# A change to a kernel

A Trainium2 kernel in raw Bass. Each change is traced through the code before it is run; then its result is given, and at the end why.

## The inputs

From the reference program:

~~~python
D_MODEL = 1024
BATCH = 1
SEQ = 1024
DEPTH = 1
FOX_HEADS = 8
FOX_HEAD_DIM = 64
FOX_WIDTH = FOX_HEADS * FOX_HEAD_DIM
Q_BLOCK = 128
RWKV_HEADS = 8
RWKV_HEAD_DIM = 64
RWKV_WIDTH = RWKV_HEADS * RWKV_HEAD_DIM
DECAY_LORA = 64
AAA_LORA = 64
GATE_LORA = 128
LN_X_EPS = 64e-5
N_BRANCHES = 2
SHIFT_WIDTH = 3 * RWKV_WIDTH + DECAY_LORA + AAA_LORA + GATE_LORA
IN_SPLITS = [FOX_WIDTH, 2 * FOX_WIDTH, 3 * FOX_WIDTH, 3 * FOX_WIDTH + FOX_HEADS,
             3 * FOX_WIDTH + FOX_HEADS + SHIFT_WIDTH]
D_IN = 3 * FOX_WIDTH + FOX_HEADS + SHIFT_WIDTH + N_BRANCHES * D_MODEL
RWKV_SPLITS = [RWKV_WIDTH, 2 * RWKV_WIDTH, 3 * RWKV_WIDTH, 3 * RWKV_WIDTH + DECAY_LORA,
               3 * RWKV_WIDTH + DECAY_LORA + AAA_LORA]
N_GROUPS = 4
EXPERTS_PER_GROUP = 8
N_EXPERTS = N_GROUPS * EXPERTS_PER_GROUP
TOP_K = 2
D_EXPERT = 512
MOE_BLOCK = 128
NORM_EPS = 1e-6
kernel_name = 'fox_rwkv7_hmoe_adaln_block'
~~~

The reference program's inputs, by name, type and shape:

~~~text
x: float32 [1, 1024, 1024]
c: float32 [1, 1024]
ada_w: float32 [1, 1024, 6144]
ada_b: float32 [1, 6144]
norm1_g: float32 [1, 1024]
w_in: float32 [1, 1024, 5384]
fox_forget_b: float32 [1, 8]
shift_mu: float32 [1, 1792]
rwkv_w0: float32 [1, 512]
rwkv_w2: float32 [1, 64, 512]
rwkv_a0: float32 [1, 512]
rwkv_a2: float32 [1, 64, 512]
rwkv_g2: float32 [1, 128, 512]
rwkv_k_k: float32 [1, 512]
rwkv_k_a: float32 [1, 512]
rwkv_r_k: float32 [1, 8, 64]
ln_x_g: float32 [1, 512]
ln_x_b: float32 [1, 512]
w_out_fox: float32 [1, 512, 1024]
w_out_rwkv: float32 [1, 512, 1024]
w_o: float32 [1, 1024, 1024]
norm2_g: float32 [1, 1024]
router_group_w: float32 [1, 1024, 4]
router_group_b: float32 [1, 4]
router_expert_w: float32 [1, 1024, 32]
router_expert_b: float32 [1, 32]
exp_w1: float32 [1, 32, 1024, 512]
exp_w3: float32 [1, 32, 1024, 512]
exp_w2: float32 [1, 32, 512, 1024]
final_g: float32 [1024]
~~~

## The kernel

This version passes the check below. Parts that the changes do not touch are left out, as marked.

~~~python
from contextlib import ExitStack
import numpy as np
import concourse.bass as bass
from concourse import mybir
F32 = mybir.dt.float32
F32R = mybir.dt.float32r
I32 = mybir.dt.int32
ALU = mybir.AluOpType
ACT = mybir.ActivationFunctionType
AX = mybir.AxisListType
P = 128
D = 1024
S = 1024
TT = S // P
KT = D // P
H = 8
HD = 64
W = H * HD
# ... lines 19 to 21 left out
SHIFT = 3 * W + 2 * LORA + GLORA
COL_V = 2 * W
COL_F = 3 * W
# ... lines 25 to 61 left out
        self.sig, self.ring = sig, ring
# ... lines 63 to 103 left out
        sb = lambda name, shape, dt=F32: ctx.enter_context(nc.sbuf_tensor(name, shape, dt))
# ... lines 105 to 200 left out
        last = nc.tensor.matmul(out, a_lo, b_hi, start=False, stop=(i == n - 1))
    return last
def project(nc, sig, bank, const, keep, ins, dram, weights):
    h_hi, h_lo, c_silu, mod_bc, ring = (keep[n] for n in ("h_hi", "h_lo", "c_silu", "mod_bc", "ring"))
    proj = weights.proj
    with ExitStack() as ctx:
        sb = lambda name, shape, dt=F32: ctx.enter_context(nc.sbuf_tensor(name, shape, dt))
# ... lines 208 to 229 left out
        def _(dve):
# ... lines 231 to 243 left out
            for half in range(2):
# ... lines 245 to 250 left out
                nc.vector.tensor_tensor_scan(ncum[:, half, :], const["ones"][0:H, 0:1].to_broadcast([H, NC5]), f_min[:], ncum[:, 0, NC5 - 1:NC5] if half else 0.0,
# ... lines 252 to 275 left out
        def _(act):
# ... lines 277 to 288 left out
            for half in range(2):
# ... lines 290 to 294 left out
                nc.scalar.activation(f_abs[:], f_abs[:], ACT.Exp, scale=-1.0).then_inc(sig("f_exp"), 1)
# ... lines 296 to 369 left out
def attend(nc, sig, bank, const, keep, ins, dram, ready):
    psum = const["psum"]
    items = [(h, t) for h in range(H) for t in range(TT)]
    with ExitStack() as ctx:
        sb = lambda name, shape, dt=F32: ctx.enter_context(nc.sbuf_tensor(name, shape, dt))
# ... lines 375 to 378 left out
        v_h = sb("v_h", [P, 2, TT, HD])
# ... lines 380 to 383 left out
        o_t = sb("att_o_t", [HD, 2, S])
# ... lines 385 to 390 left out
        def _(sp):
            def store(h):
                sp.wait_ge(sig("o_t"), 2 * (h + 1))
                sp.dma_start(dram["o_fox_t"][h * HD:(h + 1) * HD, :], o_t[:, h % 2, :]).then_inc(sig(f"o_t_out{h % 2}"), 16)
            for h in range(H):
# ... lines 396 to 398 left out
                rows = slice(h * HD, (h + 1) * HD)
                for part in range(2):
                    half = slice(part * HD, (part + 1) * HD)
                    sp.dma_start(q2[half, b, :].bitcast(F32), dram["qk"][0, part, rows, :]).then_inc(sig(f"head_in{b}"), 16)
                    for copy in range(2):
                        sp.dma_start(k2[copy * HD:(copy + 1) * HD, b, part, :].bitcast(F32), dram["qk"][1, part, rows, :]).then_inc(sig(f"head_in{b}"), 16)
# ... lines 405 to 408 left out
                if h == 1:
                    load_recur(sp, sig, ready, ins, dram)
# ... lines 411 to 417 left out
        def _(pool):
# ... lines 419 to 423 left out
            prepare_recur(nc, pool, sig, ready, ins)
        @block.tensor
        def _(pe):
# ... lines 427 to 447 left out
            def mix(n):
# ... lines 449 to 452 left out
                for k in range(t + 1):
                    last = nc.tensor.matmul(bank[6 + t // 4][0:HD, (t % 4) * P:(t % 4 + 1) * P], v_h[:, h % 2, k, :],
# ... lines 455 to 465 left out
        def _(act):
# ... lines 467 to 471 left out
                nc.scalar.activation(probs_t[:, n % 2, 0:cols], psum[:, 4 * NC5:4 * NC5 + cols], ACT.Copy).then_inc(sig("probs_t"), 1)
            for n, (h, t) in enumerate(items):
                act.wait_ge(sig("neg_max"), n + 1)
                if n >= 3:
                    act.wait_ge(sig("flipped"), n - 2)
                cols = (t + 1) * P
                nc.scalar.activation(probs[:, n % 3, 0:cols], logits[:, n % 2, 0:cols], ACT.Exp,
                                     bias=neg_max[:, n:n + 1], accum_out=row_sum[:, n:n + 1]).then_inc(sig("probs"), 1)
                if n >= 1:
                    evacuate(n - 1)
            evacuate(len(items) - 1)
        @block.vector
        def _(dve):
            def scale(n):
                dve.wait_ge(sig("probs"), n + 1)
                nc.vector.reciprocal(row_sum[:, n:n + 1], row_sum[:, n:n + 1]).then_inc(sig("row_scale"), 1)
                dve.wait_ge(sig("row_scale"), n + 1)
                if n >= 2:
                    dve.wait_ge(sig("flipped"), n - 1)
                nc.vector.tensor_scalar(diag[:, n % 2, :], const["ident"][:], row_sum[:, n:n + 1], None, ALU.mult).then_inc(sig("diag"), 1)
            def finish(m):
                h, half = m // 2, m % 2
                dve.wait_ge(sig("mixed"), TT * h + 4 * (half + 1))
                if h >= 2 and half == 0:
                    dve.wait_ge(sig(f"o_t_out{h % 2}"), 16 * (h // 2))
                nc.vector.tensor_copy(o_t[:, h % 2, half * NC5:(half + 1) * NC5], bank[6 + half][0:HD, :]).then_inc(sig("o_t"), 1)
            dve.wait_ge(sig("att_const"), 2)
            for n, (h, t) in enumerate(items):
                cols = (t + 1) * P
                lg = logits[:, n % 2, :]
                dve.wait_ge(sig("scores_full"), n + 1)
                if t == 0:
                    head_here(dve, h)
                if n >= 2:
                    dve.wait_ge(sig("probs"), n - 1)
                nc.vector.scalar_tensor_tensor(out=lg[:, 0:cols], in0=scores(n)[:, 0:cols], scalar=HD ** -0.5,
                                               in1=gate_bias[:, h % 2, 0:cols], op0=ALU.mult, op1=ALU.add).then_inc(sig("scores_read"), 1)
                dve.wait_ge(sig("scores_read"), n + 1)
                nc.vector.tensor_tensor(lg[:, t * P:cols], lg[:, t * P:cols], causal[:], ALU.add).then_inc(sig("masked"), 1)
                dve.wait_ge(sig("masked"), n + 1)
                nc.vector.tensor_reduce(neg_max[:, n:n + 1], lg[:, 0:cols], AX.X, ALU.max, negate=True).then_inc(sig("neg_max"), 1)
                if n >= 1:
                    scale(n - 1)
                if n >= 6 and n % 4 == 2:
                    finish(n // 4 - 1)
            scale(len(items) - 1)
            finish(2 * H - 1)
RECUR_ROWS = ["rwkv_w0", "rwkv_a0", "rwkv_k_k", "rwkv_k_a", "rwkv_r_k", "ln_x_g", "ln_x_b"]
def recur_buffers(nc, ctx):
    sb = lambda name, shape: ctx.enter_context(nc.sbuf_tensor(name, shape, F32))
    return {
        "cur": sb("rw_cur", [P, 2, SHIFT]),
        "prev": sb("rw_prev", [P, SHIFT]),
        "mu_bc": sb("mu_bc", [P, SHIFT]),
        "rows": sb("rw_rows", [P, len(RECUR_ROWS), W]),
        "lora_w": sb("lora_w", [P, 2, W]),
        "gate_w": sb("gate_w", [P, W]),
# ... lines 529 to 534 stand in the diff
    sp.dma_start(ready["prev"][:], dram["p_rwkv"][0:P, :]).then_inc(sig("prev_in"), 16)
    for i, n in enumerate(RECUR_ROWS):
        src = ins[n] if n != "rwkv_r_k" else ins[n].rearrange("l h d -> l (h d)")
        sp.dma_start(ready["rows"][:, i, :], src.partition_broadcast(P).rearrange("p a n -> p (a n)")).then_inc(sig("rows_in"), 16)
    sp.dma_start(ready["lora_w"][0:LORA, 0, :], ins["rwkv_w2"][0]).then_inc(sig("rows_in"), 16)
    sp.dma_start(ready["lora_w"][LORA:2 * LORA, 1, :], ins["rwkv_a2"][0]).then_inc(sig("rows_in"), 16)
    sp.dma_start(ready["gate_w"][:], ins["rwkv_g2"][0]).then_inc(sig("rows_in"), 16)
def prepare_recur(nc, pool, sig, ready, ins):
    link = Link(pool, sig("pool_link_a"))
    tri, off_t, in_chunk, lora_w = (ready[n] for n in ("tri", "off_t", "in_chunk", "lora_w"))
    def select(ap, pattern, cm, base, op):
        link(nc.gpsimd.affine_select(out=ap, in_=ap, compare_op=op, fill=0.0, base=base,
                                     pattern=pattern, channel_multiplier=cm))
    pool.dma_start(ready["mu_bc"][:], ins["shift_mu"].partition_broadcast(P).rearrange("p a n -> p (a n)")).then_inc(sig("mu_in"), 16)
    link(nc.gpsimd.memset(lora_w[LORA:2 * LORA, 0, :], 0.0))
# ... lines 550 to 555 stand in the diff
        m = tri[:, i, :].rearrange("p (c t) -> p c t", c=2)
        select(m, [[-CHUNK, 2], [0, CHUNK]], 1, 0, ALU.is_ge)
        select(m, [[CHUNK, 2], [0, CHUNK]], -1, CHUNK - 1, ALU.is_ge)
        select(m, [[CHUNK, 2], [1, CHUNK]], -1, 0, ALU.is_ge if i else ALU.is_gt)
    for i in range(6):
        n = 1 << i
        m = off_t[:, i, :].rearrange("p (b u v) -> p b u v", u=2, v=n)
        select(m, [[0, P // (2 * n)], [1, 2], [0, n]], 0, -1, ALU.is_ge)
        select(m, [[-2 * n, P // (2 * n)], [0, 2], [0, n]], 1, 0, ALU.is_ge)
        select(m, [[2 * n, P // (2 * n)], [0, 2], [0, n]], -1, n - 1, ALU.is_ge)
    pool.wait_ge(sig("mu_in"), 16)
    pool.wait_ge(sig("cur_in"), 16)
    pool.wait_ge(sig("prev_in"), 16)
    token_shift(nc, link, ready["cur"][:, 0, :], ready["prev"], ready["mu_bc"])
    pool.wait_ge(sig("rows_in"), 16 * (len(RECUR_ROWS) + 3))
def token_shift(nc, link, cur, prev, mu_bc):
    link(nc.gpsimd.tensor_tensor(prev[:], prev[:], cur, ALU.subtract))
    link(nc.gpsimd.tensor_tensor(prev[:], prev[:], mu_bc[:], ALU.mult))
    link(nc.gpsimd.tensor_tensor(cur, cur, prev[:], ALU.add))
def recur(nc, sig, bank, const, keep, ready, dram):
    ident = const["ident"]
    LEVELS = 5
    PAIRS = H // 2
    with ExitStack() as ctx:
# ... lines 580 to 585 stand in the diff
        gate = sb("rw_gate", [P, 2, W])
        sw = sb("sw", [P, W])
        aa = sb("aa", [P, W])
# ... lines 589 to 595 stand in the diff
        norm_k = sb("norm_k", [P, H])
# ... lines 597 to 606 stand in the diff
        inv_t = sb("inv_t", [P, 2, H, P])
        a_off = sb("a_off", [P, 2, H, P])
# ... lines 609 to 616 stand in the diff
            return ap.rearrange("p (h d) -> p h d", d=n)
        def head(h):
            return slice(h * HD, (h + 1) * HD)
        def pair(j):
            return slice(j * P, (j + 1) * P)
        def tokens(ch):
            return slice(ch * CHUNK, (ch + 1) * CHUNK)
        def at(t, *pieces):
            if 0 <= t < TT:
                for piece in pieces:
                    piece(t)
        @block.sync
        def _(sp):
            def load(t):
                if t >= 2:
                    sp.wait_ge(sig("bonus_v"), t - 1)
                    sp.wait_ge(sig("v_m"), t - 1)
                sp.dma_start(cur[:, t % 2, :], dram["p_rwkv"][1 + t * P:1 + (t + 1) * P, :]).then_inc(sig(f"cur_in{t % 2}"), 16)
                if t >= 2:
                    sp.wait_ge(sig("shifted"), t - 1)
                sp.dma_start(prev[:], dram["p_rwkv"][t * P:(t + 1) * P, :]).then_inc(sig("prev_in"), 16)
            def store(t):
                sp.wait_ge(sig("tile_done"), t + 1)
                sp.dma_start(dram["o_rwkv"][t * P:(t + 1) * P, :], y[:, t % 2, :]).then_inc(sig(f"o_out{t % 2}"), 16)
            load(1)
            for t in range(TT + 1):
                at(t + 2, load)
                at(t - 1, store)
            for b in range(2):
                sp.wait_ge(sig(f"o_out{b}"), 16 * TT // 2)
        @block.gpsimd
        def _(pool):
            link = Link(pool, sig("pool_link_r"))
            def shift(t):
                pool.wait_ge(sig(f"cur_in{t % 2}"), 16 * ((t + 1) // 2))
                pool.wait_ge(sig("prev_in"), 16 * t)
                token_shift(nc, link, cur[:, t % 2, :], prev, mu_bc)
                nc.gpsimd.nop().then_inc(sig("shifted"), 1)
            def part_v(t):
                if t >= 1:
                    pool.wait_ge(sig("shifted"), t)
                if t >= 2:
                    pool.wait_ge(sig("y_sum"), t - 1)
                c = cur[:, t % 2, 2 * W:3 * W]
                link(nc.gpsimd.tensor_copy(v_m[tokens(0), t % 2, 0, :], c[tokens(0), :]))
                nc.gpsimd.tensor_copy(v_m[tokens(1), t % 2, 1, :], c[tokens(1), :]).then_inc(sig("v_m"), 1)
                pool.wait_ge(sig("v_m"), t + 1)
            def key_norm(t):
                pool.wait_ge(sig("kk_ss"), t + 1)
                nc.gpsimd.tensor_tensor(norm_k[:], norm_k[:], const["neghalf"][:], ALU.pow).then_inc(sig("kk_rn"), 1)
            def y_norm(t):
                pool.wait_ge(sig("y_var"), t + 1)
                nc.gpsimd.tensor_tensor(norm_y[:], norm_y[:], const["neghalf"][:], ALU.pow).then_inc(sig("y_rstd"), 1)
            def off(i):
                def piece(t):
                    n = LEVELS * t + i
                    for g in range(2):
                        if i == 0:
                            pool.wait_ge(sig("gram"), 2 * (H * t + 4 * (g + 1)))
                        if n >= 2:
                            pool.wait_ge(sig("grow_full"), 2 * (n - 2) + g + 1)
                        hs = slice(4 * g, 4 * g + 4)
# ... lines 679 to 687 stand in the diff
                at(t, off(2), off(3), off(4))
                at(t - 1, y_norm)
                at(t + 1, part_v)
                at(t + 2, shift)
                at(t + 1, off(0))
        @block.scalar
        def _(act):
            def copy(out, ps, name):
                nc.scalar.activation(out, ps, ACT.Copy).then_inc(sig(name), 1)
            def lora_in(t):
                c = cur[:, t % 2, :]
                if t >= 1:
                    act.wait_ge(sig("shifted"), t)
                nc.scalar.activation(lora[:, 0:LORA], c[:, 3 * W:3 * W + LORA], ACT.Tanh).then_inc(sig("lora"), 1)
                copy(lora[:, LORA:2 * LORA], c[:, 3 * W + LORA:3 * W + 2 * LORA], "lora")
                nc.scalar.activation(lora[:, P:2 * P], c[:, 3 * W + 2 * LORA:SHIFT], ACT.Tanh, scale=0.5).then_inc(sig("lora"), 1)
            def lora_flipped(t):
                act.wait_ge(sig("lora_flipped"), t + 1)
                copy(lora_t[:], bank[4][:, 0:2 * P], "lora_t")
            def decay_tanh(t):
                act.wait_ge(sig("z_biased"), t + 1)
                nc.scalar.activation(sw[:], sw[:], ACT.Tanh, scale=0.5).then_inc(sig("z_tanh"), 1)
            def rate_tanh(t):
                act.wait_ge(sig("a_biased"), t + 1)
                nc.scalar.activation(aa[:], aa[:], ACT.Tanh, scale=0.5).then_inc(sig("a_tanh"), 1)
            def decays(t):
                act.wait_ge(sig("sum_in_full"), t + 1)
                nc.scalar.activation(p_in[:], bank[4], ACT.Exp, scale=-EXPM05).then_inc(sig("p_in"), 1)
                nc.scalar.activation(p_inv[:], bank[4], ACT.Exp, scale=EXPM05).then_inc(sig("p_inv"), 1)
                act.wait_ge(sig("sum_ex_full"), t + 1)
# ... lines 718 to 726 stand in the diff
                    ps = bank[4 + j % 2]
                    act.wait_ge(sig("fm_full"), PAIRS * t + j + 1)
                    copy(fm_ar[:, t % 2, j].rearrange("p a t -> p (a t)"), ps[:, 0:2 * P], "fm")
                    for h in range(2):
                        rows_h = slice(h * HD, (h + 1) * HD)
                        copy(fm_bk[rows_h, 2 * j + h].rearrange("p a t -> p (a t)"), ps[rows_h, 2 * P:4 * P], "fm")
                return piece
            def first(g):
                def piece(t):
                    act.wait_ge(sig("first_full"), 2 * t + g + 1)
                    copy(inv[:, 4 * g:4 * g + 4].rearrange("p h s -> p (h s)"), bank[4 + g], "first")
                return piece
            def grown(i, g):
                def piece(t):
                    hs = slice(4 * g, 4 * g + 4)
                    act.wait_ge(sig("inv_full"), 2 * (LEVELS * t + i) + g + 1)
                    if i < LEVELS - 1:
                        copy(inv[:, hs].rearrange("p h s -> p (h s)"), bank[2], "inv")
                    copy(inv_t[:, t % 2, hs].rearrange("p h s -> p (h s)"), bank[3], "inv_t")
                return piece
            def keys_v(t):
                act.wait_ge(sig("xv_full"), t + 1)
                copy(xv[:, t % 2, :], bank[5], "xv")
            def gates(t):
                act.wait_ge(sig("g_full"), t + 1)
                if t >= 2:
                    act.wait_ge(sig("tile_done"), t - 1)
                copy(gate[:, t % 2, :], bank[4], "gate")
            def read_w(t):
                act.wait_ge(sig("w_full"), t + 1)
                copy(w_t[:].rearrange("p j t -> p (j t)"), bank[7], "w_t")
            def read_sa(ch):
                def piece(t):
# ... lines 760 to 766 stand in the diff
                at(t, first(1))
                at(t + 1, lora_flipped)
                at(t, grown(0, 0))
                at(t - 1, read_sa(0))
                at(t + 1, decay_tanh)
                at(t, grown(0, 1))
                at(t + 1, rate_tanh)
                at(t, grown(1, 0))
                at(t + 1, decays)
                at(t, grown(1, 1))
                at(t - 1, read_sa(1))
                at(t, grown(2, 0))
                at(t + 1, chunk_decay)
                at(t, grown(2, 1))
                at(t + 1, flipped(0), flipped(1))
                at(t, grown(3, 0))
                at(t + 1, flipped(2), flipped(3))
                at(t, grown(3, 1), grown(4, 0), grown(4, 1))
                at(t + 1, first(0), keys_v, gates)
        @block.tensor
        def _(pe):
            mm = nc.tensor.matmul
            def flip_lora(t):
                pe.wait_ge(sig("lora"), 3 * (t + 1))
                pe.wait_ge(sig("lora_sig"), t + 1)
                if t >= 1:
                    pe.wait_ge(sig("gate"), t)
                for i in range(2):
                    last = nc.tensor.transpose(bank[4][:, i * P:(i + 1) * P], lora[:, i * P:(i + 1) * P], ident[:])
                last.then_inc(sig("lora_flipped"), 1)
            def decay_logit(t):
                if t >= 1:
                    pe.wait_ge(sig("first"), 2 * t)
                pe.wait_ge(sig("lora_t"), t + 1)
                mm(bank[5], lora_t[:, 0:P], lora_w[:, 0, :], start=True, stop=True).then_inc(sig("z_full"), 1)
            def rate_logit(t):
                mm(bank[4], lora_t[:, 0:P], lora_w[:, 1, :], start=True, stop=True).then_inc(sig("a_full"), 1)
            def decay_sums(t):
                pe.wait_ge(sig("sw"), t + 1)
                pe.wait_ge(sig("a_biased"), t + 1)
                mm(bank[4], tri[:, 1, :], sw[:], start=True, stop=True).then_inc(sig("sum_in_full"), 1)
                mm(bank[5], tri[:, 0, :], sw[:], start=True, stop=True).then_inc(sig("sum_ex_full"), 1)
            def chunk_sums(t):
                pe.wait_ge(sig("p_in"), t + 1)
                pe.wait_ge(sig("p_inv"), t + 1)
                for j in range(PAIRS):
                    last = mm(bank[4][:, 2 * j:2 * j + 2], sw[:, pair(j)], in_chunk[:], start=True, stop=True)
                last.then_inc(sig("sum_end_full"), 1)
            def flip(j):
                def piece(t):
                    if j == 0:
                        pe.wait_ge(sig("tm"), 4 * (t + 1))
                        pe.wait_ge(sig("p_end"), t + 1)
                        pe.wait_ge(sig("p_ex"), t + 1)
                    if j >= 2:
                        pe.wait_ge(sig("fm"), 3 * (PAIRS * t + j - 1))
# ... lines 823 to 826 left out
            def products(h):
                def piece(t):
                    if h == 0:
                        pe.wait_ge(sig("fm"), 3 * (PAIRS * t + 3))
                    elif h == 1:
                        pe.wait_ge(sig("fm"), 3 * PAIRS * (t + 1))
# ... lines 833 to 836 left out
                    mm(ps[:, 0:2 * P], fm_bk[:, h, 0, :], ar, start=True, stop=True)
                    mm(ps[:, 2 * P:4 * P], fm_bk[:, h, 1, :], ar, start=True, stop=True).then_inc(sig("gram_full"), 1)
# ... lines 839 to 850 left out
            def keys_v(t):
                pe.wait_ge(sig("gram"), 2 * H * (t + 1))
                pe.wait_ge(sig("v_m"), t + 1)
                for ch in range(2):
                    for h in range(H):
                        last = mm(bank[5][tokens(ch), head(h)], gram_a[:, h, 1, tokens(ch)], v_m[:, t % 2, ch, head(h)],
# ... lines 857 to 875 left out
                return piece
            def doubled(i, g):
                def piece(t):
                    n = 2 * (LEVELS * t + i) + g
                    pe.wait_ge(sig("grow"), n + 1)
                    if n >= 1:
                        pe.wait_ge(sig("inv_t"), n)
                        before = (LEVELS - 1) * (n // (2 * LEVELS)) * 2 + min(n % (2 * LEVELS), 2 * (LEVELS - 1))
                        pe.wait_ge(sig("inv"), before)
                    for h in range(4):
                        cols, it = slice(h * P, (h + 1) * P), inv_t[:, t % 2, 4 * g + h, :]
                        if i < LEVELS - 1:
                            mm(bank[2][:, cols], it, grow[:, 4 * g + h, :], start=True, stop=True)
                        last = mm(bank[3][:, cols], grow[:, 4 * g + h, :], it, start=True, stop=True)
                    last.then_inc(sig("inv_full"), 1)
                return piece
            def w_rows(t):
                pe.wait_ge(sig("inv_t"), 2 * LEVELS * (t + 1))
                if t >= 1:
                    pe.wait_ge(sig("state_read"), 2 * t)
                for h in range(H):
                    rows_h = slice(h % 2 * HD, (h % 2 + 1) * HD)
                    last = mm(bank[7][rows_h, pair(h // 2)], tm[:, t % 2, 0, head(h)], inv_t[:, t % 2, h, :], start=True, stop=True)
                last.then_inc(sig("w_full"), 1)
            def scan(ch):
                def piece(t):
                    n, tok = 2 * t + ch, tokens(ch)
                    pe.wait_ge(sig("w_t"), t + 1)
                    if n >= 1:
                        pe.wait_ge(sig("state_read"), n)
                    for h in range(H):
                        mm(bank[7][tok, head(h)], inv_t[:, t % 2, h, tok], xv[:, t % 2, head(h)], start=(h == 0), stop=False)
                    if n >= 1:
                        pe.wait_ge(sig("state"), n)
                    for j in range(PAIRS):
                        last = mm(bank[7][tok, pair(j)], w_t[:, j, tok], state[:, ch, j, :], start=False, stop=(j == PAIRS - 1))
                    last.then_inc(sig("sa_full"), 1)
                    if t >= 1:
                        pe.wait_ge(sig("y_sum"), t)
                    for j in range(PAIRS):
                        mm(bank[6][tok, pair(j)], fm_ar[:, t % 2, j, 1, tok], state[:, ch, j, :], start=(j == 0), stop=False)
                return piece
            def advance(ch):
                def piece(t):
                    pe.wait_ge(sig("sa"), 2 * t + ch + 1)
                    for j in range(PAIRS):
                        mm(bank[7][:, pair(j)], tm[:, t % 2, 3, pair(j)], v_m[:, t % 2, ch, pair(j)], start=True, stop=False)
                        last = mm(bank[7][:, pair(j)], tm[:, t % 2, 2, pair(j)], sa[:, ch, pair(j)], start=False, stop=True)
                    last.then_inc(sig("state_full"), 1)
                return piece
            def out(ch):
                def piece(t):
                    tok = tokens(ch)
                    for h in range(H):
                        ps = bank[6][tok, head(h)]
                        mm(ps, gram_r[:, t % 2, h, 1, tok], v_m[:, t % 2, ch, head(h)], start=False, stop=False)
# ... lines 932 to 938 stand in the diff
                at(t, first(1), offset(0, 1))
                at(t + 1, flip_lora)
                at(t, doubled(0, 0))
                at(t - 1, scan(0))
                at(t + 1, decay_logit)
                at(t, doubled(0, 1))
                at(t + 1, rate_logit)
                at(t, offset(1, 0), offset(1, 1))
                at(t - 1, advance(0))
                at(t, doubled(1, 0))
                at(t + 1, decay_sums)
                at(t, doubled(1, 1))
                at(t - 1, scan(1))
                at(t, offset(2, 0), offset(2, 1))
                at(t - 1, advance(1))
                at(t, doubled(2, 0))
                at(t - 1, out(0))
                at(t + 1, chunk_sums)
                at(t, doubled(2, 1))
                at(t - 1, out(1))
                at(t, offset(3, 0), offset(3, 1))
                at(t + 1, flip(0), flip(1))
                at(t, doubled(3, 0))
                at(t + 1, flip(2), flip(3))
                at(t, doubled(3, 1))
                at(t + 1, products(0), products(1))
                at(t, offset(4, 0), offset(4, 1))
                at(t + 1, products(2), products(3))
                at(t, doubled(4, 0))
                at(t + 1, products(4), products(5))
                at(t, doubled(4, 1))
                at(t + 1, products(6), products(7), first(0), keys_v, gates)
        @block.vector
        def _(dve):
            link = Link(dve, sig("dve_link_r"))
            tt, stt, ts = nc.vector.tensor_tensor, nc.vector.scalar_tensor_tensor, nc.vector.tensor_scalar
            def mark(ins, name, count):
                ins.then_inc(sig(name), 1)
                dve.wait_ge(sig(name), count)
            def rkv(t):
                return (cur[:, t % 2, i * W:(i + 1) * W] for i in range(3))
            def gate_half(t):
                dve.wait_ge(sig("lora"), 3 * (t + 1))
                ts(lora[:, P:2 * P], lora[:, P:2 * P], 0.5, 0.5, ALU.mult, ALU.add).then_inc(sig("lora_sig"), 1)
            def unit_keys(t):
                r, k, v = rkv(t)
                link(tt(kk[:], k, k_k, ALU.mult))
                link(tt(tmp[:], kk[:], kk[:], ALU.mult))
                link(nc.vector.tensor_reduce(norm_k[:], heads(tmp[:]), AX.X, ALU.add))
                ts(norm_k[:], norm_k[:], 1e-24, None, ALU.max).then_inc(sig("kk_ss"), 1)
            def bias(t):
                dve.wait_ge(sig("z_full"), t + 1)
                tt(sw[:], bank[5], w0, ALU.add).then_inc(sig("z_biased"), 1)
                dve.wait_ge(sig("a_full"), t + 1)
                tt(aa[:], bank[4], a0, ALU.add).then_inc(sig("a_biased"), 1)
                dve.wait_ge(sig("kk_rn"), t + 1)
                link(tt(heads(kk[:]), heads(kk[:]), norm_k[:].unsqueeze(2).to_broadcast([P, H, HD]), ALU.mult))
                dve.wait_ge(sig("z_tanh"), t + 1)
                mark(ts(sw[:], sw[:], 0.5, 0.5, ALU.mult, ALU.add), "sw", t + 1)
            def rates(t):
                r, k, v = rkv(t)
                dve.wait_ge(sig("a_tanh"), t + 1)
                link(ts(aa[:], aa[:], 0.5, 0.5, ALU.mult, ALU.add))
                link(stt(out=kp[:], in0=aa[:], scalar=1.0, in1=k_a, op0=ALU.subtract, op1=ALU.mult))
                link(stt(out=kp[:], in0=kp[:], scalar=1.0, in1=k, op0=ALU.add, op1=ALU.mult))
                link(tt(aa[:], aa[:], kk[:], ALU.mult))
            def key_vectors(t):
# ... lines 1006 to 1011 stand in the diff
                tt(tm[:, b, 3, :], kp[:], p_inv[:], ALU.mult).then_inc(sig("tm"), 1)
            def bonuses(t):
                r, k, v = rkv(t)
                link(tt(tmp[:], r, kp[:], ALU.mult))
                link(tt(tmp[:], tmp[:], r_k, ALU.mult))
                link(nc.vector.tensor_reduce(bonus[:], heads(tmp[:]), AX.X, ALU.add))
            def bonus_values(t):
                r, k, v = rkv(t)
                mark(tt(heads(bonus_v[:, t % 2, :]), heads(v), bonus[:].unsqueeze(2).to_broadcast([P, H, HD]), ALU.mult), "bonus_v", t + 1)
            def masked(*hs):
                def piece(t):
                    for h in hs:
                        ps = bank[4 + h % 2].rearrange("p (k a t) -> p k a t", k=2, a=2)
                        dve.wait_ge(sig("gram_full"), H * t + h + 1)
                        if h == 0 and t >= 1:
                            dve.wait_ge(sig("a_off"), 2 * LEVELS * t)
                        for a, dst in enumerate((gram_a[:, h], gram_r[:, t % 2, h])):
                            tt(dst, ps[:, :, a, :], tri[:, a, :].unsqueeze(1).to_broadcast([P, 2, P]), ALU.mult).then_inc(sig("gram"), 1)
                return piece
            ident_h = ident[:].unsqueeze(1).to_broadcast([P, 4, P])
            def first(g):
                def piece(t):
                    hs = slice(4 * g, 4 * g + 4)
                    dve.wait_ge(sig("gram"), 2 * (H * t + 4 * (g + 1)))
                    link(tt(inv_t[:, t % 2, hs], gram_a[:, hs, 0, :], off_t[:, 0, :].unsqueeze(1).to_broadcast([P, 4, P]), ALU.mult))
                    mark(tt(inv_t[:, t % 2, hs], inv_t[:, t % 2, hs], ident_h, ALU.add), "inv_first", 2 * t + g + 1)
                return piece
            def grown(i):
                def piece(t):
                    for g in range(2):
                        dve.wait_ge(sig("grow_full"), 2 * (LEVELS * t + i) + g + 1)
                        tt(grow[:, 4 * g:4 * g + 4], heads(bank[g], P), ident_h, ALU.add).then_inc(sig("grow"), 1)
                return piece
            def advance(ch):
                def piece(t):
                    n = 2 * t + ch
                    dve.wait_ge(sig("state_full"), n + 1)
                    nxt = state[:, 1 - ch]
                    halves = [(slice(h * HD, (h + 1) * HD), slice(h * HD, (h + 1) * HD)) for h in range(2)]
                    for ks, vs in halves:
                        last = tt(nxt[ks, :, vs], heads(bank[7], P)[ks, :, vs], state[ks, ch, :, vs], ALU.add)
                        if ks.start == 0:
# ... lines 1054 to 1060 stand in the diff
                return piece
            def y_moments(t):
                yt = y[:, t % 2, :]
                dve.wait_ge(sig("y_full"), 2 * (t + 1))
                if t >= 2:
                    dve.wait_ge(sig(f"o_out{t % 2}"), 16 * (t // 2))
                mark(nc.vector.tensor_copy(yt, bank[6]), "y_sum", t + 1)
                link(nc.vector.tensor_reduce(norm_y[:], heads(yt), AX.X, ALU.add))
                link(ts(norm_y[:], norm_y[:], 1.0 / HD, None, ALU.mult))
                link(tt(heads(yt), heads(yt), norm_y[:].unsqueeze(2).to_broadcast([P, H, HD]), ALU.subtract))
                link(tt(tmp[:], yt, yt, ALU.mult))
                link(nc.vector.tensor_reduce(norm_y[:], heads(tmp[:]), AX.X, ALU.add))
                ts(norm_y[:], norm_y[:], 1.0 / HD, LN_EPS, ALU.mult, ALU.add).then_inc(sig("y_var"), 1)
            def y_finish(t):
                yt = y[:, t % 2, :]
                dve.wait_ge(sig("y_rstd"), t + 1)
                link(tt(heads(yt), heads(yt), norm_y[:].unsqueeze(2).to_broadcast([P, H, HD]), ALU.mult))
                link(tt(yt, yt, ln_g, ALU.mult))
                link(tt(yt, yt, ln_b, ALU.add))
                link(tt(yt, yt, bonus_v[:, t % 2, :], ALU.add))
                dve.wait_ge(sig("gate"), t + 1)
                mark(tt(yt, yt, gate[:, t % 2, :], ALU.mult), "tile_done", t + 1)
            for t in range(-1, TT + 1):
                at(t + 1, gate_half)
                at(t, grown(0))
                at(t + 1, unit_keys, bias)
                at(t, grown(1))
# ... lines 1088 to 1095 stand in the diff
                at(t - 1, y_finish)
                at(t + 1, bonus_values, masked(0, 1))
                at(t, grown(4))
                at(t + 1, masked(2, 3), first(0), masked(4, 5, 6, 7), first(1))
def merge(nc, sig, bank, const, keep, ins, dram):
    with ExitStack() as ctx:
        sb = lambda name, shape: ctx.enter_context(nc.sbuf_tensor(name, shape, F32))
        raw = sb("mg_raw", [P, KT, D])
        mixed_t = sb("mg_mixed_t", [P, KT, S])
        blend(nc, sig, bank, const, ins, dram, raw, mixed_t)
        sig.next_stage("blend")
        outward(nc, sig, bank, const, keep, ins, dram, raw, mixed_t)
def load_rows(sp, sig, raw, first, src):
    src = src.rearrange("(k p) n -> p k n", p=P)
    for k in range(0, src.shape[1], 2):
        sp.dma_start(raw[:, first + k:first + k + 2, :], src[:, k:k + 2, :]).then_inc(sig(f"raw_in{(first + k) // 2}"), 16)
def blend(nc, sig, bank, const, ins, dram, raw, mixed_t):
    ident, psum = const["ident"], const["psum"]
    WK = W // P
    with ExitStack() as ctx:
        sb = lambda name, shape, dt=F32: ctx.enter_context(nc.sbuf_tensor(name, shape, dt))
        w_r = sb("bl_w_r", [P, 2, KT, D], F32R)
        gates = sb("bl_gates", [P, 2, 2 * D])
        o_in = sb("bl_o_in", [P, 2, 2, W])
        o_r = sb("bl_o_r", [P, 2, 2, 2, W], F32R)
        mixed = sb("bl_mixed", [P, 2, D])
        block = ctx.enter_context(nc.Block("blend"))
        @block.sync
        def _(sp):
            def load(t):
                b = t % 2
                rows = slice(t * P, (t + 1) * P)
                if t >= 2:
                    sp.wait_ge(sig("o_fox_lo"), t - 1)
                    sp.wait_ge(sig("o_flipped"), t - 1)
                sp.dma_start(o_in[:, b, 1, :], dram["o_rwkv"][rows, :]).then_inc(sig(f"o_rwkv_in{b}"), 16)
                sp.dma_start(o_in[:, b, 0, :].rearrange("p (k t) -> p k t", t=P),
                             dram["o_fox_t"][:, rows].rearrange("(k p) t -> p k t", p=P)).then_inc(sig(f"o_fox_in{b}"), 16)
            def load_gates(t):
                if t >= 2:
                    sp.wait_ge(sig("mixed"), 2 * (t - 1))
                sp.dma_start(gates[:, t % 2, :], dram["gates"][t * P:(t + 1) * P, :]).then_inc(sig(f"gates_in{t % 2}"), 16)
            load_rows(sp, sig, raw, 0, ins["w_out_fox"][0])
            load(0)
            load_rows(sp, sig, raw, WK, ins["w_out_rwkv"][0])
            load_gates(0)
            load(1)
            load_gates(1)
            sp.wait_ge(sig("w_lo"), KT)
            load_rows(sp, sig, raw, 0, ins["w_o"][0])
            load(2)
            for t in range(2, TT):
                if t + 1 < TT:
                    load(t + 1)
                load_gates(t)
            for c in range(KT // 2):
# ... lines 1152 to 1192 left out
        def _(act):
# ... lines 1194 to 1203 left out
            def weights_high(ks):
                for k in ks:
# ... lines 1206 to 1218 left out
        def _(dve):
# ... lines 1220 to 1226 left out
            def weights_low(ks):
                for k in ks:
# ... lines 1229 to 1251 left out
def outward(nc, sig, bank, const, keep, ins, dram, raw, mixed_t):
# ... lines 1253 to 1255 left out
    with ExitStack() as ctx:
        sb = lambda name, shape, dt=F32: ctx.enter_context(nc.sbuf_tensor(name, shape, dt))
# ... lines 1258 to 1362 left out
        def _(dve):
# ... lines 1364 to 1394 left out
            tt(logits, bank[7][:, 0:TT * GE].rearrange("p (t e) -> p t e", e=GE),
               b_route[:].unsqueeze(1).to_broadcast([P, TT, GE]), ALU.add).then_inc(sig("logits"), 1)
            dve.wait_ge(sig("logits"), 1)
def route(nc, sig, bank, const, keep, ins, dram):
# ... lines 1399 to 1401 left out
    with ExitStack() as ctx:
        sb = lambda name, shape, dt=F32: ctx.enter_context(nc.sbuf_tensor(name, shape, dt))
        ones = sb("rt_ones", [P, P])
        before = sb("rt_before", [P, P])
# ... lines 1406 to 1442 left out
        def bt(ap, n):
            return ap.unsqueeze(2).to_broadcast([P, TT, n])
        def be(ap, n):
            return ap.unsqueeze(1).to_broadcast([P, TT, n])
# ... lines 1447 to 1450 left out
        def _(pool):
# ... lines 1452 to 1461 left out
            nc.gpsimd.nop().then_inc(sig("rt_const"), 1)
        @block.scalar
        def _(act):
            act.wait_ge(sig("rt_gshift"), 1)
            nc.scalar.activation(gexp[:], gexp[:], ACT.Exp).then_inc(sig("rt_gexp"), 1)
            act.wait_ge(sig("rt_ratio"), 1)
            nc.scalar.activation(best[:, 1, :], best[:, 1, :], ACT.Exp).then_inc(sig("rt_ratio_exp"), 1)
# ... lines 1469 to 1484 left out
        def _(dve):
# ... lines 1486 to 1499 left out
            link(tt(el[:].rearrange("p t (g e) -> p t g e", e=EPG), logits[:, :, G:G + E].rearrange("p t (g e) -> p t g e", e=EPG),
                    ghot[:].unsqueeze(3).to_broadcast([P, TT, G, EPG]), ALU.add))
# ... lines 1502 to 1541 left out
            for j in range(2):
                tt(of_row[:, j], iota_p[:].unsqueeze(1).to_broadcast([P, TT, P]), bt(place[:, 0, j, :], P), ALU.is_equal).then_inc(sig("of_place"), 1)
                link(tt(blk_hot[:], iota_blk[:].unsqueeze(1).to_broadcast([P, TT, BLOCKS]), bt(place[:, 1, j, :], BLOCKS), ALU.is_equal))
# ... lines 1545 to 1548 left out
            link(tt(over, extra_end[0:1, :].unsqueeze(1).to_broadcast([1, OVERFLOW_BLOCKS, E]),
                    iota_b[0:1, :].unsqueeze(2).to_broadcast([1, OVERFLOW_BLOCKS, E]), ALU.is_le))
# ... lines 1551 to 1553 left out
            link(tt(table[0:1, 0, 0:OVERFLOW_BLOCKS // 2], table[0:1, 0, 0:OVERFLOW_BLOCKS // 2],
                    extra_end[0:1, E - 1:E].to_broadcast([1, OVERFLOW_BLOCKS // 2]), ALU.is_lt))
# ... lines 1556 to 1591 left out
        sb = lambda name, shape, dt=F32: ctx.enter_context(nc.sbuf_tensor(name, shape, dt))
# ... lines 1593 to 1807 left out
        sb = lambda name, shape: ctx.enter_context(nc.sbuf_tensor(name, shape, F32))
# ... lines 1809 to 1876 left out
def build(nc, ins, out):
    dram = {
        "p_rwkv": nc.dram_tensor("p_rwkv", (S + 1, SHIFT), F32, kind="Internal").ap(),
        "qk": nc.dram_tensor("qk", (2, 2, W, S), F32, kind="Internal").ap(),
        "v": nc.dram_tensor("v", (S, W), F32, kind="Internal").ap(),
        "ncum": nc.dram_tensor("ncum", (H, S), F32, kind="Internal").ap(),
        "o_fox_t": nc.dram_tensor("o_fox_t", (W, S), F32, kind="Internal").ap(),
        "o_rwkv": nc.dram_tensor("o_rwkv", (S, W), F32, kind="Internal").ap(),
# ... lines 1885 to 1889 left out
    with ExitStack() as ctx:
        sig = Signals(nc, ctx)
        psum = ctx.enter_context(nc.psum_tensor("psum", [P, 8 * NC5], F32))
        bank = [psum[:, i * NC5:(i + 1) * NC5] for i in range(8)]
        sb = lambda name, shape, dt=F32: ctx.enter_context(nc.sbuf_tensor(name, shape, dt))
# ... lines 1895 to 1910 left out
        with ExitStack() as mid:
            ready = recur_buffers(nc, mid)
            attend(nc, sig, bank, const, keep, ins, dram, ready)
            sig.next_stage("attend")
            recur(nc, sig, bank, const, keep, ready, dram)
# ... lines 1916 to 1951 left out
~~~

## The check

Each version is built for the chip and then run in the instruction-level simulator with its race detector on. The run must end, and the outputs must be finite and agree with the reference within bounds. A version can fail by a data race, a semaphore race, a deadlock, NaN or inf, wrong values, a read of memory that it has not written, or a refusal by the build. The simulator fills memory that was never written with NaN and refuses most reads of bytes that still belong to an earlier tile.

## Change 1, to the kernel above

~~~diff
--- before.py
+++ after.py
@@ -529,6 +529,10 @@
         "in_chunk": sb("in_chunk", [P, 2]),
         "tri": sb("tri", [P, 2, P]),
         "off_t": sb("off_t", [P, 6, P]),
+        "v_m": sb("v_m", [P, 2, 2, W]),
+        "fm_bk": sb("fm_bk", [P, H, 2, P]),
+        "sa": sb("sa", [P, 2, W]),
+        "state": sb("state", [P, 2, H // 2, P]),
     }
 def load_recur(sp, sig, ready, ins, dram):
     sp.dma_start(ready["cur"][:, 0, :], dram["p_rwkv"][1:1 + P, :]).then_inc(sig("cur_in"), 16)
@@ -550,6 +554,8 @@
     link(nc.gpsimd.memset(lora_w[0:LORA, 1, :], 0.0))
     for m in (tri, off_t, in_chunk):
         link(nc.gpsimd.memset(m[:], 1.0))
+    for n in ("v_m", "fm_bk", "sa", "state"):
+        link(nc.gpsimd.memset(ready[n][:], 0.0))
     select(in_chunk[:], [[-CHUNK, 2]], 1, 0, ALU.is_ge)
     select(in_chunk[:], [[CHUNK, 2]], -1, CHUNK - 1, ALU.is_ge)
     for i in range(2):
@@ -580,6 +586,7 @@
         sb = lambda name, shape: ctx.enter_context(nc.sbuf_tensor(name, shape, F32))
         cur, prev, mu_bc, rows, lora_w, gate_w, in_chunk, tri, off_t = (
             ready[n] for n in ("cur", "prev", "mu_bc", "rows", "lora_w", "gate_w", "in_chunk", "tri", "off_t"))
+        v_m, fm_bk, sa, state = (ready[n] for n in ("v_m", "fm_bk", "sa", "state"))
         w0, a0, k_k, k_a, r_k, ln_g, ln_b = (rows[:, i, :] for i in range(len(RECUR_ROWS)))
         lora = sb("lora", [P, 2 * P])
         lora_t = sb("lora_t", [P, 2 * P])
@@ -589,7 +596,7 @@
         p_in = sb("p_in", [P, W])
         p_inv = sb("p_inv", [P, W])
         p_ex = sb("p_ex", [P, W])
-        p_end = sb("p_end", [P, 2, PAIRS, 2])
+        p_end = sb("p_end", [P, 3, PAIRS, 2])
         kk = sb("kk", [P, W])
         kp = sb("kp", [P, W])
         tmp = sb("rw_tmp", [P, W])
@@ -597,10 +604,8 @@
         norm_y = sb("norm_y", [P, H])
         bonus = sb("bonus", [P, H])
         bonus_v = sb("bonus_v", [P, 2, W])
-        v_m = sb("v_m", [P, 2, 2, W])
         tm = sb("tm", [P, 2, 4, W])
         fm_ar = sb("fm_ar", [P, 2, PAIRS, 2, P])
-        fm_bk = sb("fm_bk", [P, H, 2, P])
         gram_a = sb("gram_a", [P, H, 2, P])
         gram_r = sb("gram_r", [P, 2, H, 2, P])
         inv = sb("inv", [P, H, P])
@@ -609,8 +614,6 @@
         grow = sb("grow", [P, H, P])
         xv = keep["mod_bc"][:, 4, :].rearrange("p (b n) -> p b n", b=2)
         w_t = sb("w_t", [P, PAIRS, P])
-        sa = sb("sa", [P, 2, W])
-        state = sb("state", [P, 2, PAIRS, P])
         y = sb("rw_y", [P, 2, W])
         block = ctx.enter_context(nc.Block("recur"))
         def heads(ap, n=HD):
@@ -679,9 +682,6 @@
                         nc.gpsimd.tensor_tensor(a_off[:, n % 2, hs], gram_a[:, hs, 0, :],
                                                 off_t[:, i + 1, :].unsqueeze(1).to_broadcast([P, 4, P]), ALU.mult).then_inc(sig("a_off"), 1)
                 return piece
-            for m in (v_m, fm_bk, sa, state):
-                link(nc.gpsimd.memset(m[:], 0.0))
-            nc.gpsimd.nop().then_inc(sig("zeroed"), 1)
             for t in range(-1, TT + 1):
                 at(t, off(1))
                 at(t + 1, key_norm)
@@ -718,9 +718,9 @@
                 nc.scalar.activation(p_ex[:], bank[5], ACT.Exp, scale=-EXPM05).then_inc(sig("p_ex"), 1)
             def chunk_decay(t):
                 act.wait_ge(sig("sum_end_full"), t + 1)
-                if t >= 2:
-                    act.wait_ge(sig("state"), 2 * (t - 1))
-                nc.scalar.activation(p_end[:, t % 2].rearrange("p j c -> p (j c)"), bank[4][:, 0:2 * PAIRS], ACT.Exp,
+                if t >= 3:
+                    act.wait_ge(sig("state"), 2 * (t - 2))
+                nc.scalar.activation(p_end[:, t % 3].rearrange("p j c -> p (j c)"), bank[4][:, 0:2 * PAIRS], ACT.Exp,
                                      scale=-EXPM05).then_inc(sig("p_end"), 1)
             def flipped(j):
                 def piece(t):
@@ -760,7 +760,6 @@
                     act.wait_ge(sig("sa_full"), 2 * t + ch + 1)
                     copy(sa[tokens(ch), ch, :], bank[7][tokens(ch), :], "sa")
                 return piece
-            act.wait_ge(sig("zeroed"), 1)
             for t in range(-1, TT + 1):
                 at(t + 1, lora_in)
                 at(t - 1, read_w)
@@ -932,7 +931,6 @@
                         last = mm(ps, gram_r[:, t % 2, h, 0, tok], sa[:, ch, head(h)], start=False, stop=(h == H - 1))
                     last.then_inc(sig("y_full"), 1)
                 return piece
-            pe.wait_ge(sig("zeroed"), 1)
             for t in range(-1, TT + 1):
                 at(t, offset(0, 0))
                 at(t - 1, w_rows)
@@ -1006,6 +1004,8 @@
                 r, k, v = rkv(t)
                 b = t % 2
                 dve.wait_ge(sig("p_ex"), t + 1)
+                if t >= 2:
+                    dve.wait_ge(sig("state_full"), 2 * (t - 1))
                 stt(out=tm[:, b, 0, :], in0=kk[:], scalar=-1.0, in1=p_ex[:], op0=ALU.mult, op1=ALU.mult).then_inc(sig("tm"), 1)
                 tt(tm[:, b, 1, :], r, p_in[:], ALU.mult).then_inc(sig("tm"), 1)
                 tt(tm[:, b, 2, :], aa[:], p_inv[:], ALU.mult).then_inc(sig("tm"), 1)
@@ -1054,7 +1054,7 @@
                             link(last)
                     mark(last, "state_read", n + 1)
                     for ks, vs in halves:
-                        last = tt(nxt[ks, :, vs], nxt[ks, :, vs], p_end[ks, t % 2, :, ch:ch + 1].to_broadcast([HD, PAIRS, HD]), ALU.mult)
+                        last = tt(nxt[ks, :, vs], nxt[ks, :, vs], p_end[ks, t % 3, :, ch:ch + 1].to_broadcast([HD, PAIRS, HD]), ALU.mult)
                         if ks.start == 0:
                             link(last)
                     mark(last, "state", n + 1)
@@ -1088,8 +1088,8 @@
                 at(t - 1, advance(0))
                 at(t + 1, rates)
                 at(t, grown(2))
+                at(t + 1, key_vectors)
                 at(t - 1, advance(1))
-                at(t + 1, key_vectors)
                 at(t, grown(3))
                 at(t - 1, y_moments)
                 at(t + 1, bonuses)
~~~

### Trace

1. The hunks, in order.
 - `recur_buffers`: adds `v_m`, `fm_bk`, `sa`, `state` to `ready`, so they are live during `attend` as well.
 - `prepare_recur`: four linked memsets on Pool, inside the attend block.
 - `recur`: unpacks the four names from `ready`; `p_end` goes from 2 to 3 slots; four local allocations are dropped.
 - Pool in `recur`: the memset loop and the `zeroed` increment go.
 - ACT: `chunk_decay` uses slot `t % 3` and waits `state` >= 2(t-2) from t = 3; its `zeroed` wait goes.
 - PE: its `zeroed` wait goes.
 - DVE: `key_vectors` gains a wait `state_full` >= 2(t-1) for t >= 2; `advance` reads `p_end[.., t % 3, ..]`; `key_vectors(t+1)` is issued before `advance(1)(t-1)`.

2. Space. The moved buffers are 8192 + 8192 + 4096 + 4096 = 24576 bytes per partition. `recur` had them already, so it grows only by `p_end`, from 64 to 96 bytes. Printed buffers in old `recur`: `ready` is 14336 + 7168 + 7168 + 14336 + 4096 + 2048 + 8 + 1024 + 3072 = 53256, and the rest comes to 131232, together 184488. The SBUF page of the Trainium skill gives about 208 KiB usable, 212992 bytes. So at most 28504 bytes of outer buffers are live, since that version builds. `mod_bc` takes at least 20480 of those; the constants are not printed, so whether fewer than 32 bytes remained cannot be settled exactly, but it is improbable.

3. Does `attend` still fit? It lies in the same `mid` scope with the same outer buffers, so it has at least 212992 - 28504 - 53256 - 24576 = 106656 bytes. Sizes inferred from the printed indexing: `q2` 8192, `k2` 16384, `v_h` 4096, `gate_bias` 8192, `logits` 8192, `probs` 12288, `probs_t` 8192, `o_t` 8192, about 2 KiB for `diag`, `causal` and the statistics. That is near 76 KB. Some declarations are left out, but about 30 KB remains for them.

4. Shapes and names. `state` is `[P, 2, H // 2, P]` and `PAIRS = H // 2`, so it has the old shape. `fm_bk`, `v_m` and `sa` are copied unchanged. The generator's `n` and the loop's `n` in `prepare_recur` do not disturb the later `n = 1 << i`. The memsets write SBUF on GpSimd, which is legal. A third `p_end` slot makes `t % 3` reach 2, within the shape.

5. Can the zeros be missing when `recur` reads them? The memsets go through `link` on `pool_link_a`, ahead of the selects and `token_shift`. Among the first readers are PE `scan(0)(0)` on `state[:, 0]` and `products` on `fm_bk`. The old order ran through `zeroed`; now the boundary between the attend block and the recur block orders them. The body of `Link` and the block's closing lines are left out.
 Does the passing code already need that boundary? SP's `load(1)` begins with no wait, since t = 1, and writes `prev[:]`. Pool's `token_shift` in `attend` reads and writes that same `prev`. No semaphore in `recur` orders SP after Pool there, so Pool's attend work must be finished before any recur instruction of SP. Likewise `recur` allocates its locals over the bytes attend's engines used. The boundary is therefore a barrier between engines, and it covers the memsets.

6. What else did `zeroed` order? ACT's first act is `lora_in(0)` on `cur[:, 0, :]`, shifted by Pool in `attend`; DVE's first reads of `rows` and PE's reads of `lora_w`, `tri` and `in_chunk` also follow. All are written in `attend`, the rows by DMAs for which Pool waits `rows_in` to 16 * 10. The same boundary covers them. No printed line waits on `zeroed` any more, so no waiter is stranded.
 Do the zero regions stay zero? `part_v` writes only `tokens(ch)` of chunk `ch`, `flipped` writes only `rows_h` of head `2j + h`, `read_sa` only `tokens(ch)`, and `advance` only the diagonal blocks. Yes, as before.

7. `p_end` slots. `chunk_decay(3)` writes slot 0, last read by `advance(0)(0)` and `advance(1)(0)`. These mark `state` at 1 and 2; the wait is 2(3-2) = 2. At t = 5, slot 2 was read in tile 2, whose last mark is 6, and the wait is 6. At t = 7, slot 1, tile 4, mark 10, wait 10. The first half of each multiply is linked before the second carries the mark, so both reads are covered.
 Reader after writer: `advance(t)` waits `state_full`; PE's `flip(0)(t)` waited `p_end` >= t+1 long before `advance(0)(t)` on PE. That closes the read side too.

8. ACT now learns less about DVE: one tile less of `state`. Does a later ACT write depend on that? `flipped` rewrites `fm_ar[:, t % 2]`, last read by PE `scan(1)(t-2)`. It waits `fm_full` from PE's flip, which stands after `scan(1)(t-2)` in PE's order, and matmuls complete in program order by the TensorE page of the Trainium skill. `fm_bk` is read by `products(t-1)`, also earlier on PE. Neither relies on `state`.

9. `tm` reuse. `key_vectors(2)` rewrites `tm[:, 0]`. Readers of tile 0 are `flip(0)`, `w_rows(0)` and the PE `advance(0)` and `advance(1)`. The last increments `state_full` to 2, and the new wait is 2(2-1) = 2. At t = 4: tile 2's advance ends at 6, and the wait is 6. At t = 7: tile 5's ends at 12, and the wait is 12. All other tile readers precede it on PE. For t = 0 and 1 the slots are first used. This replaces the protection formerly given by `advance(1)`'s own wait.

10. Can that wait deadlock? In iteration t = 1, DVE stops in `key_vectors(2)` for PE `advance(1)(0)`. PE needs, in order: `doubled(1,1)(1)` (DVE `grown(1)(1)`, earlier), `scan(1)(0)` with `state_read` >= 1 and `state` >= 1 (DVE `advance(0)(0)`, earlier), `offset(2, .)(1)` with bank reads from `grown(1)` and Pool's `a_off`, then `sa` >= 2. ACT reaches `read_sa(1)(0)` after `decays(2)` and `grown(1, 1)(1)`, which need PE's `decay_sums(2)`, before `scan(1)`, and `doubled(1,1)(1)`. `decay_sums(2)` needs `sw` and `a_biased`, both from DVE `bias(2)`, earlier. Pool's `off(2)(1)` needs `gram` and older `grow_full`. The offset body is partly left out; its printed companions show no DVE need beyond `grown(2)`. No cycle.

11. `chunk_decay(2)` on ACT comes after `read_sa(1)(0)`; it needs PE `chunk_sums(2)`, which follows `doubled(2,0)(1)` and so DVE `grown(2)(1)`, issued before `key_vectors(2)`. `out(0)(0)` before it on PE needs only `sa` and `gram_r`. No cycle there either. At t = 3 the wait on `state` >= 2 is met by the previous iteration's `advance(1)(0)`.

12. Inputs of the moved `key_vectors(t+1)`: `rates(t+1)` still precedes it and links `kp` and `aa`; `kk` is linked in `bias`. `p_ex` >= t+1 is waited for, as before, and `p_in` and `p_inv` precede `p_ex` in ACT's strict FIFO. The old order placed one more `state_full` wait before it, which the new wait equals. `advance(1)(t-1)` now comes later, but reads only bank 7, `state` and `p_end`; PE `w_rows(t)` still waits `state_read` >= 2t before rewriting bank 7. This closes.

13. Weighing: the riskiest new access is the `tm[:, b, ...]` write ahead of `advance(1)`, closed by `dve.wait_ge(sig("state_full"), 2 * (t - 1))`. The dropped `zeroed` order rests on the stage boundary, which SP's unguarded `load(1)` shows to exist. Space keeps a small doubt. The forecast is a pass.

Verdict before the run: it passes the check (chance of passing: 90 in 100).

### Result

The version passed the check.

## Why change 1 passed

A near version failed with a data race:

~~~text
RaceCondition: Single-core race (core 0)
WRITE(tm) without proper synchronization with prior op READ(tm) which is PE instruction #3374, but this WRITE is only synchronized with PE instructions through #3372.
Prior Instruction I-7571 :  PE Matmult out=[dt.float32@psum_set+3584:[[4096, 128], [1, 128]]] in=[dt.float32@sa_set+512:[[1024, 128], [1, 128]], dt.float32@tm_set+1024:[[4096, 128], [1, 128]]] start_tensor_calc=False stop_tensor_calc=True tile_size=(128, 128) tile_position=(0, 0) 
[cut]
~~~

From that version to this one:

~~~diff
--- before.py
+++ after.py
@@ -1005,4 +1005,6 @@
                 b = t % 2
                 dve.wait_ge(sig("p_ex"), t + 1)
+                if t >= 2:
+                    dve.wait_ge(sig("state_full"), 2 * (t - 1))
                 stt(out=tm[:, b, 0, :], in0=kk[:], scalar=-1.0, in1=p_ex[:], op0=ALU.mult, op1=ALU.mult).then_inc(sig("tm"), 1)
                 tt(tm[:, b, 1, :], r, p_in[:], ALU.mult).then_inc(sig("tm"), 1)
~~~

The riskiest place is `at(t + 1, key_vectors)`, now issued before `at(t - 1, advance(1))`. `key_vectors(t)` rewrites `tm[:, t % 2]`, which PE `advance(1)(t-2)` still reads. In the old order, DVE's own `advance(1)` waited on `state_full` first. The new line `dve.wait_ge(sig("state_full"), 2 * (t - 1))` restores exactly that: for t = 2 it asks for 2, the increment on the last matmul of `advance(1)(0)`.

The near version lacks this line and races. Its message names a PE read of `tm_set+1024`, that is `tm[:, 0, 2, pair(0)]`, with `sa_set+512`, that is `sa[:, 1, pair(0)]`, into offset 3584 (bank 7). That is the second matmul of `advance(1)`, j = 0. The write is likely `tt(tm[:, b, 2, :], ...)`. PE was synchronized only through #3372, likely the end of `offset(2, 1)`, which `grown(2)` waits for.

The deciding rule comes from the code and the message: a wait that covers the old slot's last reader must precede the rewrite by another engine.

The other moves hold too. Three `p_end` slots match `state` >= 2(t-2), and the memsets finish in the attend stage. The stage boundary is not printed.

On a chip. No chip run of this version is shown, and a pass in the simulator leaves that open.

The trace in hindsight. The forecast was right. Step 9 decided it: 2, 6 and 12 recount correctly for t = 2, 4 and 7, and the near version's race is the fault that this wait prevents.

Step 10 is false in "Pool's `off(2)(1)` needs `gram`": that wait is under `if i == 0`, so `off(2)` itself waits only on `grow_full`, at 11 and 12. Step 11 is false in "needs only `sa` and `gram_r`": `out` also reads `v_m`, which PE waited for earlier in `keys_v`. Neither changes the verdict.

Steps 2 and 3 rested on declarations left out, step 5 on an inferred stage boundary, and step 10 on an `offset` body partly left out. The pass settles the space, zeroing and deadlock doubts for the build and simulator.

To carry over. When a change moves a write to a double-buffered tile ahead of a step whose wait covered the slot's last reader, check that an equal wait on that reader now stands before the write, and recount its value for each slot reuse.
